# A change to a kernel

A Trainium2 kernel in raw Bass. Each change is traced through the code before it is run; then its result is given, and at the end why.

## The inputs

From the reference program:

~~~python
D_MODEL = 1024
BATCH = 1
SEQ = 512
DEPTH = 2
N_MIXERS = 2
N_A = (DEPTH + 1) // 2
N_B = DEPTH // 2
A_HEADS = 16
A_KV_HEADS = 4
A_GROUP = A_HEADS // A_KV_HEADS
A_HEAD_DIM = 64
A_QKV = A_HEADS * A_HEAD_DIM + 2 * A_KV_HEADS * A_HEAD_DIM
WINDOW = 128
BLK = 128
B_HEADS = 16
Q_LORA = 384
KV_LORA = 256
NOPE_DIM = 64
ROPE_DIM = 32
V_DIM = 64
B_IN = Q_LORA + KV_LORA + ROPE_DIM
ROPE_THETA = 10000.0
D_FF = int(math.ceil(8 * D_MODEL / 3 / 256) * 256)
EPS = 1e-6
NEG = -1e30
kernel_name = "hybrid_swa_sink_alibi_mla_swiglu_encoder"
_drawn_inputs = setup_inputs
def setup_inputs(seed: int = 0) -> dict:
    key = jax.random.key(seed)
    ks = jax.random.split(key, 20)
    def w(k, shape, fan_in):
        return jax.random.normal(k, shape, jnp.float32) * (fan_in ** -0.5)
    def gain(k, shape):
        return 1.0 + 0.02 * jax.random.normal(k, shape, jnp.float32)
    x = jax.random.normal(ks[0], (BATCH, SEQ, D_MODEL), jnp.float32)
    offset = jax.random.randint(ks[1], (BATCH, 1), 0, 1024, dtype=jnp.int32)
    positions = offset + jnp.arange(SEQ, dtype=jnp.int32)[None, :]
    return {
        "x": x,
        "positions": positions,
        "norm_mix": gain(ks[2], (DEPTH, D_MODEL)),
        "norm_ffn": gain(ks[3], (DEPTH, D_MODEL)),
        "a_w_qkv": w(ks[4], (N_A, D_MODEL, A_QKV), D_MODEL),
        "a_sink": 0.5 * jax.random.normal(ks[5], (N_A, A_HEADS), jnp.float32),
        "a_w_o": w(ks[6], (N_A, A_HEADS * A_HEAD_DIM, D_MODEL), A_HEADS * A_HEAD_DIM),
        "b_w_in": w(ks[7], (N_B, D_MODEL, B_IN), D_MODEL),
        "b_g_q": gain(ks[8], (N_B, Q_LORA)),
        "b_g_kv": gain(ks[9], (N_B, KV_LORA)),
        "b_w_uq": w(ks[10], (N_B, Q_LORA, B_HEADS * (NOPE_DIM + ROPE_DIM)), Q_LORA),
        "b_w_ukv": w(ks[11], (N_B, KV_LORA, B_HEADS * (NOPE_DIM + V_DIM)), KV_LORA),
        "b_w_o": w(ks[12], (N_B, B_HEADS * V_DIM, D_MODEL), B_HEADS * V_DIM),
        "ffn_w_gu": w(ks[13], (DEPTH, D_MODEL, 2 * D_FF), D_MODEL),
        "ffn_w_down": w(ks[14], (DEPTH, D_FF, D_MODEL), D_FF),
        "final_norm": gain(ks[15], (D_MODEL,)),
    }
def setup_inputs(seed=0):
    import zlib
    import numpy as np
    out = dict(_drawn_inputs(seed))
    spreads = {}
    factors = {'norm_mix': 5.948,
     'norm_ffn': 2.866,
     'a_sink': 5.193,
     'b_g_q': 8.0,
     'b_g_kv': 8.0,
     'final_norm': 2.86}
    for name, (base, spread) in spreads.items():
        noise = np.random.default_rng([zlib.crc32(name.encode()), seed]).standard_normal(out[name].shape)
        drawn = base * np.exp(spread * noise) if base else spread * noise
        out[name] = __import__('jax').numpy.asarray(drawn.astype(out[name].dtype))
    for name, factor in factors.items():
        out[name] = (out[name] * factor).astype(out[name].dtype)
    return out
~~~

## The kernel

This version passes the check below. Parts that the changes do not touch are left out, as marked.

~~~python
from contextlib import ExitStack
import numpy as np
import concourse.bass as bass
from concourse import mybir
F32 = mybir.dt.float32
F32R = mybir.dt.float32r
I32 = mybir.dt.int32
ALU = mybir.AluOpType
ACT = mybir.ActivationFunctionType
AX_X = mybir.AxisListType.X
P = 128
D = 1024
# ... lines 13 to 20 left out
QL, KVL, ROPE, NOPE = 384, 256, 32, 64
B_IN = QL + KVL + ROPE
QK = NOPE + ROPE
DFF = 2816
FB = DFF // P
HALF = FB // 2
EPS = 1e-6
MASKED = -1e36
SLOT = HALF * P
SA = 1 + 3 * P
C_K, C_V, C_Q, C_WOA = 0, 2, 4, 10
C_FFN0 = C_WOA + KD
C_HALF = 2 * HALF + KD
C_LAT = C_FFN0 + 2 * C_HALF
C_B = C_LAT + 4
C_WOB = C_B + 2 * GROUPS
C_FFN1 = C_WOB + KD
C_END = C_FFN1 + 2 * C_HALF
W_COLS = KD * P
W_DOWN = HALF * P
W_LAT = 2 * B_IN
W_UQ = QL // P * HG * QK
W_UKV = KVL // P * HG * 2 * HD
U_K, U_WOA = 0, 2
U_FFN0 = U_WOA + KD
U_B = U_FFN0 + 2 * C_HALF
U_WOB = U_B + 4 * GROUPS
U_FFN1 = U_WOB + KD
T_A = KD
A_KB = [(0, 2), (0, 3), (1, 3), (2, 2)]
A_T0 = [0, 2, 5, 8]
A_TG = 10
A_BLOCKS = GROUPS * NT
A_SCORE_BANKS = (0, 1, 2, 7)
def a_keys(b):
    return A_KB[b % NT]
# ... lines 57 to 63 stand in the diff
B_PROJ_Q = [[0, 1, 2, 3], [8, 9, 10, 11], [14, 16, 18, 19], [22, 24, 26, 27]]
B_PROJ_K = [[4, 6], [12, 13], [20, 21], [28, 29]]
B_PROJ_V = [[5, 7], [15, 17], [23, 25], [30, 31]]
B_FREED = [(1, 1), (1, 2), (1, 3), (1, 4), (0, 1), (0, 2), (0, 3), (0, 4), (1, 5), (1, 6), (1, 7), (1, 8), (0, 5), (0, 6), (1, 9), (0, 7), (1, 10), (0, 8), (1, 11), (1, 12), (0, 9), (0, 10), (1, 13), (0, 11), (1, 14), (0, 12), (1, 15), (1, 16), (0, 13), (0, 14), (0, 15), (0, 16)]
O_NORM0, O_A = 0, 1
O_NORM1 = O_A + 4 * GROUPS
O_B = O_NORM1 + 1
O_NORM3 = O_B + 2 * GROUPS
S_A = 16
S_B = S_A + 16 * GROUPS
INV_FREQ = np.float32(10000.0) ** (-np.arange(16, dtype=np.float32) * np.float32(2.0) / np.float32(32))
ROUND = 12582912.0
SLOPES = [float(np.float32(2.0 ** (-8.0 * (i + 1) / HEADS))) for i in range(HEADS)]
TAB_STEPS = 21
LRS_KV, LRS_Q = 6, 7
def two_pi_parts():
    rest, parts = 2.0 * np.pi, []
    for _ in range(4):
        m, e = np.frexp(rest)
        part = float(np.ldexp(np.floor(m * 2048.0), int(e) - 11))
        parts.append(part)
        rest -= part
    return parts
def build(nc, x, positions, norm_mix, norm_ffn, a_w_qkv, a_sink, a_w_o, b_w_in, b_g_q, b_g_kv,
          b_w_uq, b_w_ukv, b_w_o, ffn_w_gu, ffn_w_down, final_norm, out):
    ctx = ExitStack()
    with ctx:
        place = {"at": (nc.sbuf_base + 63) // 64 * 64}
        top = nc.sbuf_usable_end
        def tile_at(name, shape, dtype, offset):
            size = 4 * int(np.prod(shape[1:]))
            assert offset + size <= top, (name, offset + size, top)
            return nc.alloc_sbuf_tensor_at(name, shape, dtype, offset=offset), offset + (size + 31) // 32 * 32
# ... lines 97 to 117 left out
        ident = tile("ident", [P, P])
# ... lines 119 to 123 left out
        g_q = tile("g_q", [P, QL // P])
        g_kv = tile("g_kv", [P, KVL // P])
# ... lines 126 to 132 left out
        cos_n = tile("cos_n", [P, NT, ROPE])
        sin_n = tile("sin_n", [P, NT, ROPE])
# ... lines 135 to 144 left out
                ("av", [P, NT, GROUPS, 2 * HD], F32R), ("oa_tmp", [P, 2 * P], F32), ("oa_sum", [P, 2 * P], F32)])
        near = [tile_at(f"near{qb}", [P, 3 * P], F32, scratch + scratch_size + qb * 4 * SLOT + 4 * W_COLS)[0]
                for qb in range(NT)]
        (k_f,) = region(scratch + 36 * 1024, [("k_f", [P, 2, T], F32)])
        q_raw0, q_raw1, q_hi0, q_hi1, q_lo0, q_lo1 = region(scratch + 49184, [
            ("q_raw0", [P, W_COLS], F32), ("q_raw1", [P, W_COLS], F32),
            ("q_hi0", [P, W_COLS], F32R), ("q_hi1", [P, W_COLS], F32R),
            ("q_lo0", [P, W_COLS], F32R), ("q_lo1", [P, W_COLS], F32R)])
        q01_raw, q01_hi, q01_lo = (q_raw0, q_raw1), (q_hi0, q_hi1), (q_lo0, q_lo1)
        pos_k, pos_q, dist_i = region(ot_start + 16 * 1024, [
            ("pos_k", [P, T], I32), ("pos_q", [P, NT], I32), ("dist_i", [P, NT, 3 * P], I32)])
        pos_r, pos_f, inv_f, ang, turns, turns_hi, half_sin = region(scratch + 44 * 1024, [
            ("pos_r", [P, NT], I32), ("pos_f", [P, NT], F32), ("inv_f", [P, 16], F32), ("ang", [P, NT, 16], F32),
            ("turns", [P, NT, 16], F32), ("turns_hi", [P, NT, 16], F32), ("half_sin", [P, NT, 16], F32)])
        f_hi, f_lo, gate_t, gate_s, hid = region(ot_start, [
            ("f_hi", [P, HALF, T], F32R), ("f_lo", [P, HALF, T], F32R),
            ("gate_t", [P, T], F32), ("gate_s", [P, T], F32), ("hid", [P, T], F32)])
        sq1, ss1, h_fin, g_fin = region(scratch + 48 * 1024, [
            ("sq1", [P, 2, T], F32), ("ss1", [P, T], F32),
            ("h_fin", [P, 2, T], F32), ("g_fin", [P, KD, P], F32)])
        (out_n,) = region(x_start, [("out_n", [P, NT, D], F32)])
        bq_hi, bq_lo, bk_hi, bk_lo = region(x_start, [
            ("bq_hi", [P, HG, T], F32R), ("bq_lo", [P, HG, T], F32R),
            ("bk_hi", [P, HG, T], F32R), ("bk_lo", [P, HG, T], F32R)])
        cq_hi, cq_lo, ckv_hi, ckv_lo, q_n, bv, o_tmp, o_sum, s_b, bpt_hi, bpt_lo, rope_a = region(scratch, [
            ("cq_hi", [P, QL // P, T], F32R), ("cq_lo", [P, QL // P, T], F32R),
            ("ckv_hi", [P, KVL // P, T], F32R), ("ckv_lo", [P, KVL // P, T], F32R),
            ("q_n", [P, NT, HG * QK], F32),
            ("bv", [P, NT, HG, 2 * HD], F32R), ("o_tmp", [P, T], F32), ("o_sum", [P, T], F32),
            ("s_b", [P, 2, HG, T], F32),
            ("bpt_hi", [P, 2, NT, T], F32R), ("bpt_lo", [P, 2, NT, T], F32R),
            ("rope_a", [P, T], F32)])
        krope_t = ss1
# ... lines 178 to 184 stand in the diff
        x_in = [sem(f"x_in{i}") for i in range(NT)]
        gain_in = sem("gain_in")
        small_in = sem("small_in")
        pos_in = sem("pos_in")
        near_in = sem("near_in")
        oa_read = sem("oa_read")
        oa_rounded = sem("oa_rounded")
        q01_in = [sem("q0_in"), sem("q1_in")]
        q01_hi_ready = sem("q01_hi_ready")
        q01_ready = sem("q01_ready")
        q01_used = sem("q01_used")
        k_f_ready = sem("k_f_ready")
        k_hi_half = sem("k_hi_half")
        k_lo_half = sem("k_lo_half")
        ks_ready = sem("ks_ready")
        kx_in = sem("kx_in")
        v_done = sem("v_done")
        a_read = sem("a_read")
        q_tmp_ready = sem("q_tmp_ready")
        gfin_in = sem("gfin_in")
        w_in = [sem(f"w_in{i}") for i in range(2)]
        w_hi_ready = sem("w_hi_ready")
        w_ready = sem("w_ready")
        w_used = sem("w_used")
        pool_consts = sem("pool_consts")
        vec_consts = sem("vec_consts")
        q_gain_ready = sem("q_gain_ready")
        near_p = sem("near_p")
        near_v = sem("near_v")
        tab_v = sem("tab_v")
        tab_a = sem("tab_a")
        proj_done = sem("proj_done")
        proj_free = sem("proj_free")
        q_out_ready = sem("q_out_ready")
        pt_done = sem("pt_done")
        pt_hi_ready = sem("pt_hi_ready")
        pt_free = sem("pt_free")
        s_done = sem("s_done")
        o_done = sem("o_done")
        o_hi_ready = sem("o_hi_ready")
        o_free = sem("o_free")
        o_read = sem("o_read")
        o_rounded = sem("o_rounded")
        x_sq_ready = sem("x_sq_ready")
        h_act = sem("h_act")
        x_hi_ready = sem("x_hi_ready")
        x_ready = sem("x_ready")
        sq_ready = sem("sq_ready")
        ss_ready = sem("ss_ready")
        st_done = sem("st_done")
        ms_ready = sem("ms_ready")
        rms_n = sem("rms_n")
        rs_step = sem("rs_step")
        rs_n_ready = sem("rs_n_ready")
        rs_spread = sem("rs_spread")
        q_hi_ready = sem("q_hi_ready")
        q_ready = sem("q_ready")
        kp_hi_ready = sem("kp_hi_ready")
        v_hi_ready = sem("v_hi_ready")
        v_ready = sem("v_ready")
        sinkcol_ready = sem("sinkcol_ready")
        max_ready = sem("max_ready")
        exp_ready = sem("exp_ready")
        rsum_ready = sem("rsum_ready")
        p_ready = sem("p_ready")
        lat_done = sem("lat_done")
        lat_q_ready = sem("lat_q_ready")
        lat_kv_ready = sem("lat_kv_ready")
        lsq_ready = sem("lsq_ready")
        kv_sq_ready = sem("kv_sq_ready")
        lrms_ready = sem("lrms_ready")
# ... lines 256 to 261 stand in the diff
        silu_ready = sem("silu_ready")
        silu_rs_ready = sem("silu_rs_ready")
        f_hi_ready = sem("f_hi_ready")
        f_ready = sem("f_ready")
        out_ready = [sem("out_ready_v"), sem("out_ready_a")]
        out_sent = sem("out_sent")
        def wait(eng, s, value):
            eng.wait_ge(s, value)
            if not isinstance(value, int):
                eng.nop(nofuse=True)
        def wait_on(eng, s, value):
            eng.wait_ge(s, value)
        def f(ap):
            return ap.bitcast(F32)
        def raw_part(s, cols, kv):
            w = w_raw[s][:, 0:cols]
            return w if not kv else w.rearrange("p (b c d) -> p b c d", c=2, d=HD)
        def split_part(w, s, cols, kv):
            w = w[s][:, 0:cols]
            return w if not kv else w.rearrange("p (c b d) -> p b c d", c=2, d=HD)
        class Norm:
            def __init__(self, number, gain, block_sem, block_base, tiles, sums, o_index):
                self.number, self.gain, self.base = number, gain, KD * number
                self.block_sem, self.block_base = block_sem, block_base
                self.sq, self.ss = tiles
                self.sums, self.o_index = sums, o_index
        K_ORDER = [6, 7, 4, 5, 0, 1, 2, 3]
        K_HALVES = (slice(W_COLS // 2, W_COLS), slice(0, W_COLS // 2))
        later = (sq1, ss1)
        U_DOWN0 = U_FFN0 + C_HALF + 2 * HALF
        U_DOWN1 = U_FFN1 + C_HALF + 2 * HALF
        norms = [
            Norm(0, 0, None, None, (None, None), sums_n[:], O_NORM0),
# ... lines 295 to 304 left out
        uq_v = b_w_uq[0].rearrange("(k p) (g n) -> p k g n", p=P, n=HG * QK)
# ... lines 306 to 308 left out
        def _(sp):
# ... lines 310 to 363 left out
            for i in range(4):
                load(C_LAT // 2 + i // 2, i % 2, in_v[:, 2 * i:2 * i + 2, :], B_IN)
            with sp.Fori(0, GROUPS) as g:
                load(C_B // 2 + g, 0, uq_v[:, :, g, :], HG * QK)
# ... lines 368 to 379 left out
        def _(pool):
# ... lines 381 to 396 left out
            pool.memset(ident[:], 0.0).then_inc(pool_consts, 1)
            pool.wait_ge(pool_consts, 1)
            pool.affine_select(out=ident[:], in_=ident[:], compare_op=ALU.not_equal, fill=1.0, base=0,
# ... lines 400 to 515 left out
                    if second:
                        w_split_hi(c2 + j + 1, 1, cols)
                    wait(pool, silu_ready, j0 + j + 1)
                    pool.tensor_tensor(gate_s[:], gate_s[:], rs_t[:], ALU.mult).then_inc(silu_rs_ready, 1)
                    if not (first or second):
                        w_split_hi(c2 + j + 1, 1, cols)
                hidden(0, W_COLS, first=half == 0)
                hidden(1, W_COLS, second=half == 0)
                with pool.Fori(2, HALF - 1) as j:
                    hidden(j, W_COLS)
                hidden(HALF - 1, W_DOWN)
                def pair(i, cols, first=False):
                    for s in range(2):
                        if cols:
                            w_split_hi(c2 + HALF + 1 + i, s, cols)
                        if n is not None:
                            sum_squares(n, 2 * i + s, s, first=first and s == 0)
                pair(0, W_DOWN, first=True)
                with pool.Fori(1, KD // 2 - 1) as i:
                    pair(i, W_DOWN)
                pair(KD // 2 - 1, next_cols)
            wo_phase(norms[1], C_WOA)
            ffn_half(0, 0, None, W_COLS)
            pool.wait_ge(pos_in, 16)
            for i in range(ROPE // 2):
                pool.memset(inv_f[:, i:i + 1], float(INV_FREQ[i])).then_inc(pool_consts, 1)
            ffn_half(0, 1, norms[2], W_LAT)
            w_split_hi(C_LAT // 2 + 1, 0, W_LAT)
            w_split_hi(C_LAT // 2 + 1, 1, W_LAT)
            w_split_hi(C_B // 2, 0, W_UQ)
            w_split_hi(C_B // 2, 1, W_UKV, kv=True)
            pool.wait_ge(lrs_step, LRS_KV)
            for t in range(NT):
# ... lines 549 to 555 stand in the diff
                    .then_inc(krope_pool, 1)
            for hd in (2, 3):
                pool.wait_ge(krope_pool, hd - 1)
                pool.tensor_tensor(bk_lo[NOPE:QK, hd, :], krope_t[NOPE:QK, :], f(bk_hi[NOPE:QK, hd, :]),
                                   ALU.subtract).then_inc(krope_pool, 1)
            pool.wait_ge(krope_pool, 4)
            def normalise(hd, qb):
                u = HG * hd + qb
                pool.wait_ge(rsum_ready, 16 * GROUPS + u + 1)
                view = s_b[:, hd % 2, qb, :]
                pool.tensor_scalar(view, view, stat[:, 2, u % 8:u % 8 + 1], 1.0, ALU.mult, ALU.mult) \
                    .then_inc(p_ready, 1)
            def b_w_hi(g, s):
                cols = W_COLS if g == GROUPS else (W_UQ, W_UKV)[s]
                w_split_hi(C_B // 2 + g, s, cols, kv=cols == W_UKV and g < GROUPS)
            def o_split(pair):
                pool.wait_ge(o_read, 2 * pair + 2)
                pool.tensor_scalar(ot_hi[:, pair, :], o_sum[:], 1.0, 1.0, ALU.mult, ALU.mult).then_inc(o_rounded, 1)
                pool.wait_ge(o_rounded, pair + 1)
                pool.tensor_tensor(ot_lo[:, pair, :], o_sum[:], f(ot_hi[:, pair, :]), ALU.subtract).then_inc(o_free, 1)
            def b_w_rest(g, s):
                c2 = C_B // 2 + g
                cols = W_COLS if g == GROUPS else (W_UQ, W_UKV)[s]
                kv = s == 1 and g < GROUPS
                pool.wait_ge(w_hi_ready, 2 * c2 + s + 1)
                pool.wait_ge(w_ready, 2 * c2 + s)
                pool.tensor_tensor(split_part(w_lo, s, cols, kv), raw_part(s, cols, kv), f(split_part(w_hi, s, cols, kv)),
                                   ALU.subtract).then_inc(w_ready, 1)
            b_w_hi(1, 0)
            normalise(0, 0)
            b_w_rest(1, 0)
            normalise(0, 1)
            normalise(0, 2)
# ... lines 589 to 650 left out
        def _(act):
            def split_x(n, m, b, src=None):
                src = h[:, m, :] if src is None else src
                wait(act, n.block_sem, n.block_base + m + 1)
                if n.gain is not None:
                    act.activation(x_hi[:, m, :], src, ACT.Copy, scale=gains[:, n.gain, m, :]) \
# ... lines 657 to 668 left out
            def x_high(pos):
                act.wait_ge(pt_done, pos + 1)
                act.activation(x_hi[:, K_ORDER[pos], :], banks[K_ORDER[pos]][:], ACT.Copy,
                               scale=gains[:, 0, K_ORDER[pos], :]).then_inc(x_hi_ready, 1)
            def take_h(m):
                act.wait_ge(x_ready, K_ORDER.index(m) + 1)
                act.activation(h[:, m, :], banks[m][:], ACT.Copy).then_inc(h_act, 1)
            def q01_high(i):
                act.wait_ge(q01_in[i], 16)
                act.activation(q01_hi[i][:], q01_raw[i][:], ACT.Copy).then_inc(q01_hi_ready, 1)
# ... lines 679 to 706 left out
            for m in range(2):
                act.wait_ge(k_f_ready, m + 1)
                act.activation(ks_hi[:, m, :], k_f[:, m, :], ACT.Copy).then_inc(kp_hi_ready, GROUPS)
            def a_q_hi(m):
# ... lines 711 to 713 left out
                act.activation(aq_hi[:, m // 2 % 2, m % 2, :], q_tmp[:, m % 2, :], ACT.Copy).then_inc(q_hi_ready, 1)
            def a_v_hi(t):
# ... lines 716 to 720 left out
                act.activation(av[:, t, :, 0:HD], bank.rearrange("p (g d) -> p g d", g=GROUPS), ACT.Copy,
# ... lines 722 to 730 left out
            def a_pt_hi(b, i):
                unit = a_unit(b, i)
                act.wait_ge(pt_done, unit + 1)
                if i == 0 and b >= 2:
                    act.wait_ge(o_done, b - 1)
                act.activation(apt_hi[:, b % 2, i, :], banks[3 + unit % 2][:], ACT.Copy).then_inc(pt_hi_ready, 1)
            def a_w_hi(c2, s):
# ... lines 738 to 740 left out
                act.activation(w_hi[s][:, 0:W_COLS], w_raw[s][:, 0:W_COLS], ACT.Copy).then_inc(w_hi_ready, 1)
            def a_o_shift(b):
# ... lines 743 to 745 left out
                act.activation(oa_tmp[0:HD, :], banks[5][HD:P, 0:2 * P], ACT.Copy)
                act.activation(oa_tmp[HD:P, :], banks[5][0:HD, 2 * P:4 * P], ACT.Copy).then_inc(o_hi_ready, 1)
            oa_sum_q = oa_sum[:].rearrange("p (a q) -> p a q", a=2)
            def a_o_hi(b):
                act.wait_ge(oa_read, b + 1)
                act.activation(ot_hi_q[:, b // NT, :, b % NT, :], oa_sum_q, ACT.Copy).then_inc(oa_rounded, 1)
# ... lines 752 to 822 left out
            def ffn_half(layer, half, n):
                u0 = (U_FFN0, U_FFN1)[layer] + half * C_HALF
                j0 = (2 * layer + half) * HALF
                with act.Fori(0, HALF) as j:
# ... lines 827 to 829 left out
                    act.activation(f_hi[:, j, :], hid[:], ACT.Copy).then_inc(f_hi_ready, 1)
# ... lines 831 to 840 left out
            def lat_copy(t):
# ... lines 842 to 845 left out
                act.activation(lat[:, t, 0:QL], banks[2 * t][:, 0:QL], ACT.Copy).then_inc(lat_q_ready, 1)
            def lat_square(t):
# ... lines 848 to 850 left out
                act.activation(lat_sq[:], lat[:, t, 0:QL], ACT.Square, scale=QL ** -0.5,
                               accum_out=lat_stat[:, 0, t:t + 1]).then_inc(lsq_ready, 1)
            def b_pt_hi(unit, src, dst, scale):
                wait(act, pt_done, unit + 1)
                act.activation(dst, src, ACT.Copy, scale=scale).then_inc(pt_hi_ready, 1)
            def cq_high(half):
                for b in range(QL // P):
                    u = half * 3 + b
                    b_pt_hi(T_BPRE + u, lat_banks[u][:, 0:T // 2], cq_hi[:, b, half * T // 2:(half + 1) * T // 2],
# ... lines 860 to 871 left out
            act.activation(lat_stat[:, 1, :], lat_stat[:, 0, :], ACT.Sqrt).then_inc(lrms_ready, 1)
            cq_high(1)
            act.wait_ge(lsq_ready, NT)
            act.activation(lat_sq[:, 0:8], lat_sq[:, 0:8], ACT.Exp, scale=0.0)
            def b_q_out(g, t):
                if t == 0 and g:
                    act.wait_ge(pt_done, T_B + B_Q[g - 1][3] + 1)
                u = B_PROJ_Q[g][t]
                act.wait_ge(proj_done, u + 1)
                src = banks[6 + u % 2] if g else first_q_banks[t]
                act.activation(q_n[:, t, :], src[:, 0:HG * QK], ACT.Copy,
                               scale=q_scale[:, t:t + 1]).then_inc(q_out_ready, 1)
            def b_k_hi(g, i):
                u = B_PROJ_K[g][i]
                act.wait_ge(proj_done, u + 1)
                for b in range(2):
                    act.activation(bk_hi[0:NOPE, 2 * i + b, :], banks[6 + u % 2][b * HD:(b + 1) * HD, :], ACT.Copy) \
                        .then_inc(kp_hi_ready, 1)
            def b_q_hi(g, hd):
                u = T_B + B_Q[g][hd]
                act.wait_ge(pt_done, u + 1)
                act.activation(bq_hi[0:QK, hd, :], banks[3 + u % 2][0:QK, :], ACT.Copy).then_inc(pt_hi_ready, 1)
            bv_v = bv[:].rearrange("p t n d -> p (t n d)").rearrange("p (x c d) -> p x c d", c=4, d=HD)
            def b_v_hi(g, i):
                if i == 0:
                    act.wait_ge(o_done, 4 * GROUPS + HG * g)
                u = B_PROJ_V[g][i]
                act.wait_ge(proj_done, u + 1)
                act.activation(bv_v[:, 4 * i:4 * i + 4, ::3, :],
                               banks[6 + u % 2][:].rearrange("p (t s d) -> p t s d", t=4, s=2), ACT.Copy) \
                    .then_inc(v_hi_ready, 1)
            act.wait_ge(lrs_step, LRS_Q)
            for t in range(NT):
# ... lines 905 to 912 stand in the diff
                u = HG * hd + qb
                if hd >= 2 and qb == 0:
                    act.wait_ge(pt_done, T_B + B_T[hd - 2][3] + 1)
                act.wait_ge(max_ready, u + 1)
                act.activation(s_b[:, hd % 2, qb, :], banks[u % 3][:], ACT.Exp, bias=stat[:, 0, u % 8:u % 8 + 1],
                               accum_out=stat[:, 1, u % 8:u % 8 + 1]).then_inc(exp_ready, 1)
            def pt_hi(hd, i):
                u = T_B + B_T[hd][i]
                act.wait_ge(pt_done, u + 1)
                act.activation(bpt_hi[:, hd % 2, i, :], banks[3 + u % 2][:], ACT.Copy).then_inc(pt_hi_ready, 1)
            def o_shift(hd):
                act.wait_ge(o_done, 4 * GROUPS + hd + 1)
                if hd >= 2:
                    act.wait_ge(o_read, hd - 1)
                here, there = (slice(hd % 2 * HD, (hd % 2 + 1) * HD), slice((1 - hd % 2) * HD, (2 - hd % 2) * HD))
                act.activation(o_tmp[here, :], banks[5][there, :], ACT.Copy).then_inc(o_hi_ready, 1)
            def o_hi(pair):
                act.wait_ge(o_read, 2 * pair + 2)
                act.activation(ot_hi[:, pair, :], o_sum[:], ACT.Copy).then_inc(o_rounded, 1)
            b_q_hi(0, 0)
            b_k_hi(0, 0)
            b_q_hi(0, 1)
            b_v_hi(0, 0)
            b_q_hi(0, 2)
            krope_copy(1)
            expo(0, 0)
            expo(0, 1)
            expo(0, 2)
            b_k_hi(0, 1)
            b_v_hi(0, 1)
            expo(0, 3)
            b_q_hi(0, 3)
            for g in range(GROUPS):
# ... lines 946 to 1056 left out
            act.wait_ge(pt_free, T_FIN + KD)
            for t in (1, 3):
                act.activation(out_n[:, t, :], out_n[:, t, :], ACT.Copy, scale=rs_n[:, 2 * t:2 * t + 1]) \
                    .then_inc(out_ready[1], 1)
        @block.tensor
        def _(pe):
# ... lines 1063 to 1099 left out
            def spread(n):
# ... lines 1101 to 1103 left out
                for t in range(NT):
                    last = pe.transpose(banks[5][:, t * P:(t + 1) * P],
                                        rs_n[:, 2 * t:2 * t + 1].to_broadcast([P, P]), ident[:])
# ... lines 1107 to 1120 left out
            for t in range(NT):
                pe.wait_ge(x_in[t], 16)
                for m in K_ORDER:
                    last = pe.transpose(banks[m][:, t * P:(t + 1) * P], x_n[:, t, m * P:(m + 1) * P], ident[:])
                    if t == NT - 1:
                        last.then_inc(pt_done, 1)
            pe.wait_ge(h_act, 1)
            pe.wait_ge(x_ready, 1)
            for i in range(8):
                pe.matmul(banks[6][:, 0:P], ident[:], ident[:], start=True, stop=True)
# ... lines 1131 to 1189 left out
            def a_turn(b, i):
# ... lines 1191 to 1193 left out
                else:
                    pe.wait_ge(pt_free, unit - 1)
                for j, hd in enumerate((0, 2, 1, 3)):
                    if i == 0 and j != 2:
                        pe.wait_ge(p_ready, 4 * b + hd + 1)
                    last = pe.transpose(banks[3 + unit % 2][:, j * P:(j + 1) * P],
                                        s_a[:, b % 2, hd, 1 + i * P:1 + (i + 1) * P], ident[:])
                last.then_inc(pt_done, 1)
            def a_values(b, i):
                k0, nk = a_keys(b)
                pe.wait_ge(pt_free, a_unit(b, i) + 1)
# ... lines 1205 to 1314 left out
            def ffn_half(layer, half, n, fin=None):
# ... lines 1316 to 1348 left out
                def turn(m0, s):
                    pe.wait_ge(proj_free, U_DOWN1 + m0 + s + 1)
                    pe.wait_ge(pt_free, T_FIN + m0 + s - 1)
                    for t in range(NT):
                        last = pe.transpose(banks[3 + s][:, t * P:(t + 1) * P], h_fin[:, s, t * P:(t + 1) * P], ident[:])
                    last.then_inc(pt_done, 1)
# ... lines 1355 to 1371 left out
            def lat_turn(bank, b, ts):
                for i, t in enumerate(ts):
                    last = pe.transpose(bank[:, i * P:(i + 1) * P], lat[:, t, b * P:(b + 1) * P], ident[:])
                last.then_inc(pt_done, 1)
            def cq_turn(half):
                for b in range(QL // P):
                    lat_turn(lat_banks[half * 3 + b], b, (2 * half, 2 * half + 1))
            for c in range(4):
                pe.wait_ge(w_ready, C_LAT + c + 1)
                for t in range(NT):
# ... lines 1382 to 1386 left out
                    for kk in range(2):
                        k = 2 * c + kk
                        if t == 0:
                            pe.wait_ge(x_ready, norms[2].base + k + 1)
                        wh, wl = w_block(c % 2, B_IN, kk)
                        xh, xl = x_hi[:, k, t * P:(t + 1) * P], x_lo[:, k, t * P:(t + 1) * P]
                        for half, (a, b) in enumerate(((0, QL), (QL, B_IN))):
                            last = product(banks[2 * t + half][:, 0:b - a], xh, xl, wh[:, a:b], wl[:, a:b],
                                           k == 0, k == KD - 1)
                    if c == 3 and t < NT - 1:
                        last.then_inc(lat_done, 1)
                    if c == 3 and t == 2:
                        pe.wait_ge(lat_q_ready, 2)
                        pe.wait_ge(lat_kv_ready, 2)
                        pe.wait_ge(ms_ready, 3)
                        cq_turn(0)
                last.then_inc(w_used, 1)
            def proj_bank(u):
                if u >= 2:
                    by_act, count = B_FREED[u - 2]
                    pe.wait_ge(q_out_ready if by_act else proj_free, count if by_act else U_B + count)
                return banks[6 + u % 2]
            def b_q(g, t, mark=False):
                if t == 0:
                    pe.wait_ge(w_ready, C_B + 2 * g + 1)
                u = B_PROJ_Q[g][t]
                bank = proj_bank(u) if g else first_q_banks[t]
                for k in range(QL // P):
                    if g == 0 and t % 2 == 0:
                        pe.wait_ge(pt_free, T_BPRE + 3 * (t // 2) + k + 1)
                    wh, wl = w_block(0, HG * QK, k)
                    ch, cl = cq_hi[:, k, t * P:(t + 1) * P], cq_lo[:, k, t * P:(t + 1) * P]
                    last = product(bank[:, 0:HG * QK], ch, cl, wh, wl, k == 0, k == QL // P - 1, mark and k == 0)
                last.then_inc(proj_done, 1)
# ... lines 1421 to 1426 stand in the diff
                    last = product(bank[:], wh, wl, ckv_hi[:, k, :], ckv_lo[:, k, :], k == 0, k == KVL // P - 1,
                                   mark and k == 0)
                last.then_inc(proj_done, 1)
            def b_v(g, i, mark=False):
                bank = proj_bank(B_PROJ_V[g][i])
                for t in (2 * i, 2 * i + 1):
                    o = bank[:, t % 2 * HG * HD:(t % 2 + 1) * HG * HD]
                    for k in range(KVL // P):
                        wh, wl = (w[1][:, W_UKV // 2 + k * HG * HD:W_UKV // 2 + (k + 1) * HG * HD]
                                  for w in (w_hi, w_lo))
                        ch, cl = ckv_hi[:, k, t * P:(t + 1) * P], ckv_lo[:, k, t * P:(t + 1) * P]
                        last = product(o, ch, cl, wh, wl, k == 0, k == KVL // P - 1, mark and k == 0 and t == 2 * i)
                last.then_inc(proj_done, 1)
            def b_turn_q(g, hd, mark=False):
# ... lines 1441 to 1447 stand in the diff
                    if mark and t == 0:
                        last.then_inc(w_used, 1)
                last.then_inc(pt_done, 1)
            b_q(0, 0)
            pe.wait_ge(lat_q_ready, NT)
            pe.wait_ge(lat_kv_ready, NT)
            cq_turn(1)
            b_q(0, 1)
# ... lines 1456 to 1476 stand in the diff
                        pe.wait_ge(krope_pool, 4)
                u = HG * hd + qb
                pe.wait_ge(exp_ready, S_B - S_A + (u - 2 if u >= 3 else 0))
                q = (slice(0, QK), n, slice(qb * P, (qb + 1) * P))
                k = (slice(0, QK), n, slice(None))
                product(banks[u % 3][:], bq_hi[q], bq_lo[q], bk_hi[k], bk_lo[k], True, True, mark).then_inc(s_done, 1)
            def transposes(hd, i, mark=False):
                u = T_B + B_T[hd][i]
                pe.wait_ge(pt_free, u - 1)
                for qb in range(NT):
                    if i == 0:
                        pe.wait_ge(p_ready, 16 * GROUPS + HG * hd + qb + 1)
                    last = pe.transpose(banks[3 + u % 2][:, qb * P:(qb + 1) * P],
                                        s_b[:, hd % 2, qb, i * P:(i + 1) * P], ident[:])
                    if mark and qb == 0:
                        last.then_inc(w_used, 1)
                last.then_inc(pt_done, 1)
            def values(hd, i, mark=False):
                g, n = divmod(hd, HG)
                pe.wait_ge(pt_free, T_B + B_T[hd][i] + 1)
                if i == 0 and n == 0:
                    pe.wait_ge(proj_free, U_B + B_FREED[B_PROJ_V[g][1]][1])
                if i == 0:
                    if hd:
                        pe.wait_ge(o_read, hd)
                    else:
                        pe.wait_ge(o_free, O_B)
                first = pe.matmul(banks[5][:], bv[:, i, n, :], bpt_lo[:, n % 2, i, :], start=i == 0, stop=False)
                if mark:
                    first.then_inc(w_used, 1)
                last = pe.matmul(banks[5][:], bv[:, i, n, :], bpt_hi[:, n % 2, i, :], start=False, stop=i == NT - 1)
                if i == NT - 1:
# ... lines 1509 to 1669 left out
        def _(dve):
# ... lines 1671 to 1744 left out
            dve.nop().then_inc(pt_free, KD)
# ... lines 1746 to 1803 left out
            def a_pt_lo(b, i):
                unit = a_unit(b, i)
                dve.wait_ge(pt_hi_ready, unit - T_A + 1)
                dve.tensor_tensor(apt_lo[:, b % 2, i, :], banks[3 + unit % 2][:], f(apt_hi[:, b % 2, i, :]),
                                  ALU.subtract).then_inc(pt_free, 1)
# ... lines 1809 to 1916 left out
            def ffn_half(layer, half, n, next_cols, mid=None):
# ... lines 1918 to 1948 left out
                def turned(m, s):
                    wait(dve, pt_done, T_FIN + m + 1)
                    dve.tensor_tensor(out_n_v[:, :, m, :], banks[3 + s][:].rearrange("p (t n) -> p t n", t=NT),
                                      g_fin[:, m, :].unsqueeze(1).to_broadcast([P, NT, P]), ALU.mult) \
                        .then_inc(pt_free, 1)
                final = n is not None and n.gain is None
                def pair(i, cols):
                    for s in range(2):
                        m = 2 * i + s
                        if final and not (isinstance(i, int) and i == 0):
                            wait(dve, pt_done, T_FIN + m - 1)
# ... lines 1960 to 1979 left out
            def angles():
                dve.wait_ge(pool_consts, 2 + ROPE // 2)
# ... lines 1982 to 2011 left out
            def kv_squares(t):
                dve.wait_ge(lat_kv_ready, t + 1)
                view = lat[:, t, QL:QL + KVL]
                dve.tensor_tensor_reduce((rope_a, rope_b)[t // 2][:, t % 2 * KVL:(t % 2 + 1) * KVL], view, view,
                                         1.0 / KVL, 0.0, ALU.mult, ALU.add, lat_stat[:, 0, NT + t:NT + t + 1]) \
                    .then_inc(kv_sq_ready, 1)
            def lat_copy(t):
# ... lines 2019 to 2022 left out
                dve.tensor_copy(lat[:, t, QL:B_IN], banks[2 * t + 1][:, 0:B_IN - QL]).then_inc(lat_kv_ready, 1)
            def b_pt_lo(unit, src, dst, hi, gain):
                wait(dve, pt_hi_ready, unit - T_A + 1)
                dve.scalar_tensor_tensor(dst, src, gain, f(hi), ALU.mult, ALU.subtract).then_inc(pt_free, 1)
            def cq_low(half):
                for b in range(QL // P):
                    u = half * 3 + b
                    cols = slice(half * T // 2, (half + 1) * T // 2)
                    b_pt_lo(T_BPRE + u, lat_banks[u][:, 0:T // 2], cq_lo[:, b, cols], cq_hi[:, b, cols], g_q[:, b:b + 1])
# ... lines 2032 to 2040 left out
            def rotate(view, cos_v, sin_v, a, b, base):
                dve.tensor_tensor(a, view, cos_v, ALU.mult).then_inc(rope_v, 1)
                dve.tensor_tensor(b[..., 0:16], view[..., 16:32], sin_v[..., 0:16], ALU.mult).then_inc(rope_v, 1)
                dve.tensor_tensor(b[..., 16:32], view[..., 0:16], sin_v[..., 16:32], ALU.mult).then_inc(rope_v, 1)
                wait(dve, rope_v, base + 3)
                dve.tensor_tensor(view, a, b, ALU.add).then_inc(rope_v, 1)
# ... lines 2047 to 2063 left out
            lrs(dve.tensor_scalar(q_scale[:], lat_stat[:, 2, 0:NT], QK ** -0.5, None, ALU.mult))
# ... lines 2065 to 2068 left out
            krope = lat[:, :, QL + KVL:B_IN]
            lrs(dve.tensor_tensor(krope, krope, rs_n[:, ::2].unsqueeze(2).to_broadcast([P, NT, ROPE]), ALU.mult))
            dve.wait_ge(tab_v, TAB_STEPS + 4)
            rotate(krope, cos_n[:], sin_n[:],
                   rope_a[:, 0:NT * ROPE].rearrange("p (t d) -> p t d", t=NT),
                   rope_b[:, 0:NT * ROPE].rearrange("p (t d) -> p t d", t=NT), 0)
            def b_rotate_q(g, half):
                dve.wait_ge(q_out_ready, 4 * g + 2 * half + 2)
                ts = slice(2 * half, 2 * half + 2)
                view = q_n[:].rearrange("p t (h d) -> p t h d", h=HG)[:, ts, :, NOPE:QK]
                shape = [P, 2, HG, ROPE]
                rotate(view, cos_n[:, ts, :].unsqueeze(2).to_broadcast(shape),
                       sin_n[:, ts, :].unsqueeze(2).to_broadcast(shape),
                       rope_a[:].rearrange("p (t h d) -> p t h d", t=NT, h=HG)[:, ts],
                       rope_b[:].rearrange("p (t h d) -> p t h d", t=NT, h=HG)[:, ts], 8 * g + 4 * half + 4)
            def b_k_lo(g, i):
                bank = banks[6 + B_PROJ_K[g][i] % 2]
                for b in range(2):
                    dve.wait_ge(kp_hi_ready, 2 * GROUPS + 4 * g + 2 * i + b + 1)
                    ins = dve.tensor_tensor(bk_lo[0:NOPE, 2 * i + b, :], bank[b * HD:(b + 1) * HD, :],
                                            f(bk_hi[0:NOPE, 2 * i + b, :]), ALU.subtract)
                    if b:
                        ins.then_inc(proj_free, 1)
            def b_q_lo(g, hd):
                u = T_B + B_Q[g][hd]
                dve.wait_ge(pt_hi_ready, u - T_A + 1)
                dve.tensor_tensor(bq_lo[0:QK, hd, :], banks[3 + u % 2][0:QK, :], f(bq_hi[0:QK, hd, :]),
                                  ALU.subtract).then_inc(pt_free, 1)
            bv_v = bv[:].rearrange("p t n d -> p (t n d)").rearrange("p (x c d) -> p x c d", c=4, d=HD)
            def b_v_lo(g, i):
                wait(dve, v_hi_ready, GROUPS + 2 * g + i + 1)
                dve.tensor_tensor(bv_v[:, 4 * i:4 * i + 4, 1:3, :],
                                  banks[6 + B_PROJ_V[g][i] % 2][:].rearrange("p (t s d) -> p t s d", t=4, s=2),
                                  f(bv_v[:, 4 * i:4 * i + 4, ::3, :]), ALU.subtract).then_inc(proj_free, 1)
            dve.wait_ge(rope_v, 4)
            b_rotate_q(0, 0)
# ... lines 2105 to 2119 stand in the diff
                dve.wait_ge(s_done, 16 * GROUPS + u + 1)
                dve.tensor_reduce(stat[:, 0, u % 8:u % 8 + 1], banks[u % 3][:], AX_X, ALU.max, negate=True) \
                    .then_inc(max_ready, 1)
            def inv(hd, qb):
                invert_sum(16 * GROUPS + HG * hd + qb + 1, HG * hd + qb)
            def pt_lo(hd, i):
                u = T_B + B_T[hd][i]
                dve.wait_ge(pt_hi_ready, u - T_A + 1)
                dve.tensor_tensor(bpt_lo[:, hd % 2, i, :], banks[3 + u % 2][:], f(bpt_hi[:, hd % 2, i, :]),
                                  ALU.subtract).then_inc(pt_free, 1)
            def o_add(hd):
                dve.wait_ge(o_hi_ready, 4 * GROUPS + hd + 1)
                if hd >= 2:
                    dve.wait_ge(o_free, O_B + hd // 2)
                rows = slice(hd % 2 * HD, (hd % 2 + 1) * HD)
                dve.tensor_tensor(o_sum[rows, :], banks[5][rows, :], o_tmp[rows, :], ALU.add).then_inc(o_read, 1)
            def o_lo(pair):
                dve.wait_ge(o_rounded, pair + 1)
                dve.tensor_tensor(ot_lo[:, pair, :], o_sum[:], f(ot_hi[:, pair, :]), ALU.subtract).then_inc(o_free, 1)
            def b_w_lo(g, s, part):
                cols = W_COLS if g == GROUPS else (W_UQ, W_UKV)[s]
                w_half_lo(C_B // 2 + g, s, cols, part, kv=s == 1 and g < GROUPS)
            b_q_lo(0, 0)
            b_k_lo(0, 0)
            b_v_lo(0, 0)
            maximum(0, 0)
            b_q_lo(0, 1)
            maximum(0, 1)
            inv(0, 0)
            maximum(0, 2)
            krope_lo(1)
            inv(0, 1)
            maximum(0, 3)
# ... lines 2153 to 2299 left out
            dve.wait_ge(pt_free, T_FIN + KD)
# ... lines 2301 to 2318 left out
~~~

## The check

Each version is built for the chip and then run in the instruction-level simulator with its race detector on. The run must end, and the outputs must be finite and agree with the reference within bounds. A version can fail by a data race, a semaphore race, a deadlock, NaN or inf, wrong values, a read of memory that it has not written, or a refusal by the build. The simulator fills memory that was never written with NaN and refuses most reads of bytes that still belong to an earlier tile. The race detector takes semaphore waits and drains, with what follows from them, as order. Queue order serves between TensorE's matmuls and transposes, except in the row-tile case below; on another engine it does not order a compute instruction's write after an earlier compute instruction's read, whatever the distance. It also counts as data races, when nothing orders them, two engines on one PSUM bank and 32-partition quadrant, reads included; two matmuls from different row tiles of one tiling mode into one bank and quadrant; and two Pool instructions in which different Q7 cores both read or both write the same 16 partitions, the cores being counted from each operand's start partition. A wait on an engine's compute instruction covers its earlier compute instructions. Most reads of SBUF or PSUM bytes last written under another tensor's name are refused, padding included.

## Change 1, to the kernel above

~~~diff
--- before.py
+++ after.py
@@ -57,7 +57,7 @@
 def a_unit(b, i):
     return KD + A_TG * (b // NT) + A_T0[b % NT] + i
 T_BPRE = T_A + A_TG * GROUPS
-T_B = T_BPRE + 9
+T_B = T_BPRE + 8
 B_T = [[4, 5, 6, 7], [8, 9, 10, 11], [13, 14, 15, 17], [19, 20, 21, 22], [24, 25, 26, 27], [28, 29, 30, 31], [33, 34, 35, 37], [39, 40, 41, 42], [44, 45, 46, 47], [48, 49, 50, 51], [53, 54, 55, 57], [59, 60, 61, 62], [64, 65, 66, 67], [68, 69, 70, 71], [72, 73, 74, 75], [76, 77, 78, 79]]
 B_Q = [[0, 1, 2, 3], [12, 16, 18, 23], [32, 36, 38, 43], [52, 56, 58, 63]]
 T_FIN = T_B + 5 * HG * GROUPS
@@ -178,7 +178,7 @@
         rope_b = rs_t
         lat, lat_sq = region(scratch + 54 * 1024, [("lat", [P, NT, B_IN], F32), ("lat_sq", [P, QL], F32)])
         banks = [ctx.enter_context(nc.psum_tensor(f"bank{i}", [P, T], F32)) for i in range(8)]
-        lat_banks = [banks[b] for b in (0, 1, 2, 3, 4, 5, 3, 4, 5)]
+        lat_banks = [banks[b] for b in (0, 1, 2, 3, 4, 5, 2, 5)]
         first_q_banks = [banks[b] for b in (0, 6, 7, 1)]
         def sem(name):
             return ctx.enter_context(nc.semaphore(name))
@@ -256,6 +256,8 @@
         lrs_step = sem("lrs_step")
         latn_ready = sem("latn_ready")
         rope_v = sem("rope_v")
+        krope_turned = sem("krope_turned")
+        krope_copied = sem("krope_copied")
         krope_hi = sem("krope_hi")
         krope_ready = sem("krope_ready")
         krope_pool = sem("krope_pool")
@@ -549,7 +551,7 @@
                 view = lat[:, t, QL:QL + KVL]
                 pool.tensor_scalar(view, view, lat_stat[:, 2, NT + t:NT + t + 1], 1.0, ALU.mult, ALU.mult) \
                     .then_inc(latn_ready, 1)
-            pool.wait_ge(pt_free, T_BPRE + 9)
+            pool.wait_ge(krope_copied, 1)
             pool.wait_ge(latn_ready, NT)
             for hd in (2, 3):
                 pool.tensor_scalar(bk_hi[NOPE:QK, hd, :], krope_t[NOPE:QK, :], 1.0, 1.0, ALU.mult, ALU.mult) \
@@ -905,8 +907,10 @@
                 b_q_out(0, t)
             for b in range(KVL // P):
                 b_pt_hi(T_BPRE + 6 + b, lat_banks[6 + b][:], ckv_hi[:, b, :], g_kv[:, b:b + 1])
-            act.wait_ge(pt_free, T_BPRE + 9)
-            act.activation(bk_hi[NOPE:QK, 0, :], krope_t[NOPE:QK, :], ACT.Copy).then_inc(pt_hi_ready, 1)
+            act.wait_ge(krope_turned, 1)
+            act.activation(krope_t[NOPE:QK, :], banks[0][0:ROPE, :], ACT.Copy).then_inc(krope_copied, 1)
+            act.wait_ge(krope_copied, 1)
+            act.activation(bk_hi[NOPE:QK, 0, :], krope_t[NOPE:QK, :], ACT.Copy).then_inc(krope_hi, 1)
             def krope_copy(hd):
                 act.activation(bk_hi[NOPE:QK, hd, :], krope_t[NOPE:QK, :], ACT.Copy).then_inc(krope_hi, 1)
             def expo(hd, qb):
@@ -1421,6 +1425,7 @@
             def b_k(g, i, mark=False):
                 if i == 0:
                     pe.wait_ge(w_ready, C_B + 2 * g + 2)
+                    pe.wait_ge(pt_free, T_BPRE + 8)
                 bank = proj_bank(B_PROJ_K[g][i])
                 for k in range(KVL // P):
                     wh, wl = (w[1][:, k * HG * HD + i * P:k * HG * HD + (i + 1) * P] for w in (w_hi, w_lo))
@@ -1441,7 +1446,7 @@
                 if hd == 0:
                     pe.wait_ge(rope_v, 8 * g + 12)
                 u = T_B + B_Q[g][hd]
-                pe.wait_ge(pt_free, u - 1)
+                pe.wait_ge(pt_free, u - 1 if g or hd > 1 else T_BPRE + 6)
                 for t in range(NT):
                     last = pe.transpose(banks[3 + u % 2][0:QK, t * P:(t + 1) * P],
                                         q_n[:, t, hd * QK:(hd + 1) * QK], ident[:])
@@ -1456,21 +1461,22 @@
             b_q(0, 2)
             b_q(0, 3)
             pe.wait_ge(latn_ready, NT)
+            pe.wait_ge(pt_free, T_BPRE + 6)
             for b in range(KVL // P):
-                pe.wait_ge(pt_free, T_BPRE + 3 + b + 1)
                 lat_turn(lat_banks[6 + b], QL // P + b, range(NT))
             pe.wait_ge(rope_v, 4)
-            pe.wait_ge(pt_free, T_BPRE + 6)
+            pe.wait_ge(q_out_ready, 1)
             for t in range(NT):
-                last = pe.transpose(banks[5][0:ROPE, t * P:(t + 1) * P], lat[:, t, QL + KVL:B_IN], ident[:])
-            last.then_inc(pt_done, 1)
-            pe.wait_ge(pt_free, T_BPRE + 8)
+                last = pe.transpose(banks[0][0:ROPE, t * P:(t + 1) * P], lat[:, t, QL + KVL:B_IN], ident[:])
+            last.then_inc(krope_turned, 1)
             def scores(hd, qb, mark=False):
                 g, n = divmod(hd, HG)
                 if qb == 0:
                     pe.wait_ge(pt_free, T_B + B_Q[g][n] + 1)
                     if n % 2 == 0:
                         pe.wait_ge(proj_free, U_B + B_FREED[B_PROJ_K[g][n // 2]][1])
+                    if hd == 0:
+                        pe.wait_ge(krope_copied, 1)
                     if g == 0 and n < 2:
                         pe.wait_ge(krope_ready, n + 1)
                     if g == 0 and n == 2:
@@ -2105,15 +2111,10 @@
             b_rotate_q(0, 1)
             for b in range(KVL // P):
                 b_pt_lo(T_BPRE + 6 + b, lat_banks[6 + b][:], ckv_lo[:, b, :], ckv_hi[:, b, :], g_kv[:, b:b + 1])
-            dve.wait_ge(pt_done, T_BPRE + 9)
-            dve.wait_ge(rope_v, 4)
-            dve.tensor_copy(krope_t[NOPE:QK, :], banks[5][0:ROPE, :]).then_inc(pt_free, 1)
             def krope_lo(hd):
-                if hd:
-                    dve.wait_ge(krope_hi, hd)
+                dve.wait_ge(krope_hi, hd + 1)
                 dve.tensor_tensor(bk_lo[NOPE:QK, hd, :], krope_t[NOPE:QK, :], f(bk_hi[NOPE:QK, hd, :]), ALU.subtract) \
                     .then_inc(krope_ready, 1)
-            dve.wait_ge(pt_hi_ready, T_BPRE + 9 - T_A)
             krope_lo(0)
             def maximum(hd, qb):
                 u = HG * hd + qb
~~~

### Trace

1. Hunks in order:
   - `T_B` goes from `T_BPRE + 9` to `T_BPRE + 8`, so every B turn unit and `T_FIN` move down by one, and `banks[3 + u % 2]` swaps parity.
   - `lat_banks[6:8]` goes from banks 3, 4 to banks 2, 5.
   - Two semaphores are added: `krope_turned` and `krope_copied`.
   - Pool: waits on `krope_copied` instead of `pt_free`.
   - ACT: copies bank 0 to `krope_t`, then to `bk_hi[NOPE:QK, 0]`, with `krope_hi` instead of `pt_hi_ready`.
   - `b_k`: a new wait, `pt_free` 56.
   - `b_turn_q`: the wait for g=0, hd 0 and 1 becomes `T_BPRE + 6`.
   - PE: kv turns wait once; krope turns go to bank 0 without `pt_done`; `scores(0, 0)` waits on `krope_copied`.
   - DVE: its krope copy is removed; `krope_lo(hd)` waits for `krope_hi` at `hd + 1`.

2. Unit numbers. With KD=8, GROUPS=4 and NT=4, `T_BPRE` = 8+40 = 48. The cq units are 48..53 and the ckv units 54, 55. `T_B` = 56 and `T_FIN` = 136. `pt_done` reaches 54 after `cq_turn(1)` and 56 after the kv turns. The krope turn adds nothing, and `b_turn_q(0,0)` makes it 57. `b_q_hi(0,0)` waits for u+1 = 57. This agrees.

3. `pt_hi_ready`. ACT reaches 46 after cq and 48 after ckv. The old krope increment is gone, and `b_q_hi(0,0)` gives 49. `b_q_lo(0,0)` waits for 56-8+1 = 49. `pt_free` reaches 54 and 56, then 57 after `b_q_lo(0,0)`. `scores(0,0)` waits for `T_B + 0 + 1` = 57. This agrees.

4. Can the new parity overwrite a bank still in use? `b_turn_q(0,0)` is u=56, bank 3, whose last user is cq unit 51. `b_turn_q(0,1)` is u=57, bank 4, whose last user is unit 52. The wait of 54 covers both. hd=2 is u=58, bank 3, wait 57, so unit 56 is free. hd=3 is u=59, bank 4, wait 58. `transposes(0,0)` is u=60, bank 3, wait 59. A middle unit, `B_T[7][0]`=39, is u=95, bank 4, wait 94, so unit 93 is free. The last, `B_T[15][3]`=79, is u=135, bank 4, wait 134, so unit 133 is free. The offsets 0..79 appear once each. Closed.

5. Do the final turns depend on the parity of `T_FIN`? They use `banks[3 + s]`. For m0=0, s=0 the wait is `pt_free` 135, freeing units through 134, which is bank 3's last B unit. For s=1 the wait is 136, freeing unit 135 on bank 4. The relation is tighter than before, when unit 136 sat in bank 3.

6. kv turns in banks 2 and 5. Bank 2 was written for cq unit 50 and bank 5 for unit 53. `pe.wait_ge(pt_free, T_BPRE + 6)` = 54 comes after DVE's reads, each of which waited for the ACT reads. The first Q banks are 0, 6, 7, 1, so neither is touched. ACT takes unit 54 from bank 2, then unit 55 from bank 5. DVE reads unit 54 after `pt_hi_ready` 47 and unit 55 after 48, so the two engines never share a bank here. Next writers: `scores(0,2)` on bank 2 follows `pt_free` 57 in the PE queue, and `values(0,0)` on bank 5 waits for `T_B + 4 + 1` = 61. Both exceed 56.

7. krope in bank 0. Its earlier occupants are cq unit 48 and `b_q(0,0)`. The first is freed by 54. `b_q_out(0,0)` is the only reader of the second and gives `q_out_ready` 1, which PE waits for. The source `lat[:, t, 640:672]` is rotated by DVE, whose fourth `rope_v` increment follows its final add; PE waits for 4. Output is rows 0:32 of bank 0, four blocks of 128 columns, filling 512 columns.

8. Can another PE write meet ACT's read of bank 0? After `krope_turned`, the next printed bank 0 write is `scores(0,0)`, u=0. Its qb==0 branch has `pe.wait_ge(krope_copied, 1)`, incremented on the ACT copy itself. `b_q` for g≥1 uses banks 6 and 7. Closed.

9. Operand legality of the new ACT copy. It reads PSUM fp32 at partitions 0:32 and writes SBUF fp32 at 64:96. Starts are quadrant starts, and `o_shift` also moves partitions between operands. The PSUM page of the Trainium skill lets ScalarE read PSUM. The following `bk_hi` copy reads `krope_t` on the same engine, and the explicit `act.wait_ge(krope_copied, 1)` stands between them.

10. Who last used the bytes of `krope_t`? It is `ss1`, at scratch+52 KiB. Earlier Pool, DVE or PE use belongs to the norm. PE issues `krope_turned` after its lat products, gated by `x_ready`, and after `rope_v` 4, which covers earlier DVE work. ACT's write follows that. Readers are Pool (`krope_copied`), ACT, and DVE (`krope_hi` ≥ 1, later on the same ACT queue than the copy). Rows 64:96 are all written under this name before the first read.

11. Later overwrite of these bytes. `s_b` starts at scratch+38 KiB, so `s_b[:, 1, 3, :]` begins at 38+14 = 52 KiB: exactly `krope_t`. `expo(1,3)` waits `max_ready` 8. DVE's `krope_lo(1)` precedes `maximum(0,3)` on its queue, so DVE's reads are covered, and through `krope_hi` 2 the ACT copies as well. Pool finishes its krope work (`krope_pool` 4) before `normalise(0,0)`, hence before the `p_ready` that `transposes(0,0)` needs. The order of `pt_hi(0, ..)` against `expo(1,3)` is in left-out lines; this chain does not involve the changed waits.

12. `lat` at scratch+54 KiB lies under `bpt_hi`. PE's krope and kv reads precede later `pt_done` increments that ACT waits for before `pt_hi`. Closed. The destinations `bk_hi` and `bk_lo` overlay the x area; writes by ACT, Pool and DVE all descend from `krope_turned`, after PE's last `x_hi` read.

13. Removed waits. PE lost `pt_free` `T_BPRE + 8` before the projections. `b_k(0,0)` now waits 56, which covers `ckv_hi` and `ckv_lo`; `b_v(0,0)` has no such wait itself, so must it come after `b_k(0,0)`? `B_PROJ_K[0][0]`=4 and `B_PROJ_V[0][0]`=5 put it second, and ACT's own sequence agrees; the PE call order is left out. DVE lost `pt_done` 57, but its next `bk_lo` write waits on `krope_hi` 1.

14. `krope_hi` counts: hd 0 gives 1 and `krope_copy(1)` gives 2; DVE waits for 1, then 2. All increments come from ACT. `krope_ready` still counts 1, 2 on DVE.

15. Deadlock? PE's kv turns need `latn_ready` (Pool, after `lrs_step`) and 54. ACT drains `b_q_out(0, 0..3)`, giving `q_out_ready` 4, then ckv. DVE rotates q, then ckv low. PE krope needs `rope_v` 4 and `q_out_ready` 1, both earlier. ACT then proceeds on `krope_turned`, DVE on `krope_hi`, PE's `b_turn_q(0,0)` on `rope_v` 12. `b_k(0,0)` needs 56, which depends only on the kv turns already issued. No cycle appears.

16. Weighing. The riskiest new access is the krope transpose and ACT copy in bank 0; `pe.wait_ge(q_out_ready, 1)` closes its start and `pe.wait_ge(krope_copied, 1)` its end. The renumbering is consistent across the three counters in the printed lines. What remains is left-out code that might hold a stale count. The forecast is that the version passes.

Verdict before the run: it passes the check (chance of passing: 88 in 100).

### Result

The version passed the check.

## Why change 1 passed

A near version failed with a data race:

~~~text
RaceCondition: Single-core race (core 0)
READ(ckv_hi_129) without proper synchronization with prior op WRITE(ckv_hi_129) which is Activation instruction #282, but this READ is only synchronized with Activation instructions through #281.
Prior Instruction I-2243 : ACT Activation wait:S[pt_done]>=55 out=[dt.float32r@ckv_hi_129_set:[[1024, 128], [1, 512]]] in=[dt.float32@bank2_set:[[512, 128], [1, 512]], 0, dt.float32@g_kv_67_set:[[2, 128], [1, 1]], 0] func=ActivationFunctionType.Copy  update:S[pt_hi_ready]++1
[cut]
~~~

From that version to this one:

~~~diff
--- before.py
+++ after.py
@@ -1426,4 +1426,5 @@
                 if i == 0:
                     pe.wait_ge(w_ready, C_B + 2 * g + 2)
+                    pe.wait_ge(pt_free, T_BPRE + 8)
                 bank = proj_bank(B_PROJ_K[g][i])
                 for k in range(KVL // P):
~~~

The weakest place is PE's first read of `ckv_hi` and `ckv_lo`. The change deletes `pe.wait_ge(pt_free, T_BPRE + 8)` after the krope turns and lowers the wait in `b_turn_q(0, 0)` and `b_turn_q(0, 1)` to `T_BPRE + 6` = 54. That covers the cq units only. The ckv units are 54 and 55, and DVE raises `pt_free` to 56 only after both ckv low parts, each of which waited for ACT's high part. The new `pe.wait_ge(pt_free, T_BPRE + 8)` in `b_k` therefore orders both tensors before the products.

The near version lacks only that line. Its message names the read of `ckv_hi` against ACT #282, which waits `pt_done` >= 55 and reads bank 2: the high part of unit 54. PE was ordered with ACT only through #281. That is likely `b_q_out(0, 3)`, reached through `rope_v` 12, since `b_rotate_q(0, 1)` waits for `q_out_ready` 4. The reader is likely `b_k(0, 0)`.

The rule comes from the check's text and the message: the semaphore waits that PE has passed must cover the producing instruction. The Trainium skill likewise calls the engines independent and synchronized only through semaphores. In the passing kernel before the change, the deleted wait, also for 56, stood ahead of these reads.

On a chip. No chip run of this version is shown, and a pass in the simulator leaves that open.

The trace in hindsight. Step 13 decided it: "`b_k(0,0)` now waits 56, which covers `ckv_hi` and `ckv_lo`". Step 15 has one false reason: 56 "depends only on the kv turns already issued". It also needs ACT's and DVE's ckv parts, and DVE's come after `b_rotate_q(0, 1)`, hence after `q_out_ready` 4; those producers were also already issued or independent of `b_k`, so no cycle follows. Step 16 ranked the bank 0 turn as riskiest, while the near run broke at the ckv reads. Step 13 left the call order of `b_k(0, 0)` and `b_v(0, 0)` to left-out lines, and step 11 left `pt_hi(0, ..)` against `expo(1,3)`; the pass settles both for the simulator, as it does step 16's doubt about a stale count.

To carry over. When a change deletes or lowers a counter wait shared by several tensors, list every later reader that relied on it and check that a remaining wait reaches the last producer's count, here 56 for the ckv pair.
